# A change to a kernel

A Trainium2 kernel in raw Bass. Each change is traced through the code before it is run; then its result is given, and at the end why.

## The inputs

From the reference program:

~~~python
D_MODEL = 1024
BATCH = 1
SEQ = 256
DEPTH = 1
D_MIX = 2 * D_MODEL
EPS = 1e-6
NEG_INF = -1e30
ATT_WIDTH = D_MIX // 4
ATT_HEAD_DIM = 64
ATT_HEADS = ATT_WIDTH // ATT_HEAD_DIM
MOBA_BLOCK = 256
MOBA_TOPK = 3
MOBA_Q_CHUNK = 32
SSM_WIDTH = D_MIX // 2
SSM_HEAD_DIM = 64
SSM_HEADS = SSM_WIDTH // SSM_HEAD_DIM
SSM_GROUPS = 2
SSM_STATE = 128
SSM_CONV = 4
SSM_CHUNK = 128
SSM_CONV_DIM = SSM_WIDTH + 2 * SSM_GROUPS * SSM_STATE
MLSTM_WIDTH = D_MIX // 4
MLSTM_HEAD_DIM = 128
MLSTM_HEADS = MLSTM_WIDTH // MLSTM_HEAD_DIM
MLSTM_CONV = 4
MLSTM_CHUNK = 128
FFN_HIDDEN = 11 * D_MODEL // 4
FFN_CONV = 3
PROJ_SIZES = (ATT_WIDTH, ATT_WIDTH, ATT_WIDTH,
              SSM_WIDTH, SSM_CONV_DIM, SSM_HEADS,
              2 * MLSTM_WIDTH, MLSTM_WIDTH, MLSTM_WIDTH,
              MLSTM_HEADS, MLSTM_HEADS)
P_IN = sum(PROJ_SIZES)
kernel_name = "hybrid_moba_ssd_mlstm_convglu"
~~~

The reference program's inputs, by name, type and shape:

~~~text
x: float32 [1, 256, 1024]
norm1_w: float32 [1, 1024]
w_in: float32 [1, 1024, 6168]
q_norm_w: float32 [1, 64]
k_norm_w: float32 [1, 64]
ssm_conv_w: float32 [1, 4, 1536]
ssm_conv_b: float32 [1, 1536]
ssm_dt_bias: float32 [1, 16]
ssm_a_log: float32 [1, 16]
ssm_d: float32 [1, 16]
ssm_norm_w: float32 [1, 1024]
mlstm_conv_w: float32 [1, 4, 1024]
mlstm_conv_b: float32 [1, 1024]
mlstm_i_bias: float32 [1, 4]
mlstm_f_bias: float32 [1, 4]
mlstm_norm_w: float32 [1, 512]
w_out: float32 [1, 2048, 1024]
norm2_w: float32 [1, 1024]
ffn_w_up: float32 [1, 1024, 5632]
ffn_conv_w: float32 [1, 3, 2816]
ffn_conv_b: float32 [1, 2816]
ffn_w_down: float32 [1, 2816, 1024]
~~~

## The kernel

This version passes the check below. Parts that the changes do not touch are left out, as marked.

~~~python
from contextlib import ExitStack
import concourse.bass as bass
from concourse import mybir
F32 = mybir.dt.float32
F32R = mybir.dt.float32r
ACT = mybir.ActivationFunctionType
ALU = mybir.AluOpType
AX = mybir.AxisListType
P = 128
EPS = 1e-6
NEG = -1e30
def build(nc, A, out):
    _, T, D = A["x"].shape
    NT = T // P
    KD = D // P
    AW, DH = D // 2, 64
    AH = AW // DH
    SW = D
    SH, NG = SW // 64, 2
    MW = D // 2
    MH = MW // P
    FH = A["ffn_w_down"].shape[1]
    FC = FH // P
    FJ = FC // 2
    GC = 512
    SCALE_A = DH ** -0.5
# ... lines 27 to 29 left out
    o_z = 3 * AW
    o_xbc = o_z + SW
    o_dt = o_xbc + SW + 2 * NG * P
    o_mqk = o_dt + SH
    o_mv = o_mqk + 2 * MW
    o_mo = o_mv + MW
# ... lines 36 to 46 stand in the diff
    with ExitStack() as ctx:
        def sb(name, shape, dt=F32):
            return ctx.enter_context(nc.sbuf_tensor(name, shape, dt))
        def sem(name):
            return ctx.enter_context(nc.semaphore(name))
        x_sb = sb("x_sb", [P, NT, D])
        wraw = sb("wraw", [P, NR, 2048])
        whi = sb("whi", [P, NR, 2048], F32R)
        wlo = sb("wlo", [P, NR, 2048], F32R)
        hT_hi = sb("hT_hi", [P, KD, T], F32R)
        hT_lo = sb("hT_lo", [P, KD, T], F32R)
        mixT_hi = sb("mixT_hi", [P, 8, T], F32R)
        mixT_lo = sb("mixT_lo", [P, 8, T], F32R)
        xn = sb("xn", [P, NT, D])
        stat = sb("stat", [P, 40])
        par = sb("par", [P, P + 4 * FC + 2])
# ... lines 63 to 78 stand in the diff
        junk = acc[:, :, :, :].rearrange("p a b t -> p (a b t)")
# ... lines 80 to 101 stand in the diff
        xw_b = sb("xw_b", [P, 1056])
        ktok = xw_b[:, 0:512].rearrange("p (h e) -> p h e", h=MH)
# ... lines 104 to 118 left out
        pj = [ctx.enter_context(nc.psum_tensor(f"pj{i}", [P, 1024], F32)) for i in range(2)]
        mx = [ctx.enter_context(nc.psum_tensor(f"mx{i}", [P, 1024], F32)) for i in range(2)]
        bank = [mx[0][:, 0:512], mx[0][:, 512:1024], mx[1][:, 0:512], mx[1][:, 512:1024]]
# ... lines 122 to 125 left out
        C_DT, C_LD, C_DTE, C_EL = (0, 16), (32, 48), 64, 80
        C_G, C_ENM, C_WI = (96, 100), (104, 108), 112
        p_n1, p_n2, p_scw, p_scb, p_mcw, p_mcb, p_mn, p_sn = 0, 8, 16, 64, 76, 108, 116, 120
        p_fcw, p_fcb, p_qn = P, P + 3 * FC, P + 4 * FC
# ... lines 130 to 143 stand in the diff
        block = ctx.enter_context(nc.Block())
# ... lines 145 to 175 left out
        def _(sp):
# ... lines 177 to 230 left out
            sp.dma_start(out[0, 0:P, :], x_sb[:, 0, :]).then_inc(s.out_done, 16)
            for half in range(2):
                cs = slice(half * 512, (half + 1) * 512)
# ... lines 234 to 240 stand in the diff
            def const(ins):
                n[0] += 1
                ins.then_inc(s.consts, 1)
                pool.wait_ge(s.consts, n[0])
            const(pool.memset(ident[:, :], 0.0))
            const(pool.affine_select(out=ident[:, :], in_=ident[:, :], compare_op=ALU.not_equal, fill=1.0, base=0,
                                     pattern=[[-1, P]], channel_multiplier=1))
            for c0, c1 in ((16, 32), (36, 64)):
# ... lines 249 to 260 stand in the diff
            const(pool.affine_select(out=cmask[:, P:384], in_=cmask[:, P:384], compare_op=ALU.is_ge, fill=NEG, base=P,
                                     pattern=[[-1, T]], channel_multiplier=1))
            const(pool.memset(mrow[:, :], 0.0))
            assert n[0] == NCONST
            pool.wait_ge(s.w_exp, MH * NT)
            wv = Wm_b[:, 0:1024].rearrange("p (a t) -> p a t", t=P)
# ... lines 267 to 282 stand in the diff
                if slot is None:
                    slot, count = u % NR, landed(u)
                act.wait_ge(wdma[slot], count)
                if not isinstance(u, int) or u >= NR:
                    act.wait_ge(s.unit_done, u - NR + 1)
                nc.scalar.copy(whi[:, slot, :], wraw[:, slot, :]).then_inc(s.hi_done, 1)
# ... lines 289 to 300 stand in the diff
                    for i in range(2):
# ... lines 302 to 327 left out
            def rows_exps():
                act.wait_ge(s.rows_mx, 1)
                nc.scalar.activation(r_dec[:, 0:P], ld[:, 0:P], ACT.Exp, bias=ld[:, P - 1:P], scale=-1.0).then_inc(s.rows_ex, 1)
                nc.scalar.activation(r_dec[:, P:T], ld[:, P:T], ACT.Exp).then_inc(s.rows_ex, 1)
                nc.scalar.activation(r_enm, r_enm, ACT.Exp, scale=-1.0).then_inc(s.rows_ex, 1)
# ... lines 333 to 339 stand in the diff
                        nc.scalar.activation(Wm[:, h, c, :], mb[:, h, c, :], ACT.Exp, scale=-1.0,
                                             bias=cols[:, C_G[c] + h:C_G[c] + h + 1]).then_inc(s.w_exp, 1)
            def bc_copy():
                act.wait_ge(s.bc_ps, 2)
                nc.scalar.copy(cb_b[:, :], bank[0]).then_inc(s.bc_copied, 1)
                nc.scalar.copy(btok[:, :, :].rearrange("p g n -> p (g n)"), bank[1][:, 0:NG * P]).then_inc(s.bc_copied, 1)
            def st_copy():
# ... lines 347 to 355 stand in the diff
                               pj[G_MV % 2][:, :].rearrange("p (c h d) -> p c h d", c=NT, h=MH)).then_inc(s.mv_ready, 1)
            def cst_copy():
                act.wait_ge(s.cst_ps, 1)
                nc.scalar.copy(four_of(Cst), four).then_inc(s.cst_copied, 1)
# ... lines 360 to 372 stand in the diff
            def mo_evac():
                group_computed(G_MO)
                nc.scalar.activation(so, pj[G_MO % 2][:, :].rearrange("p (c n) -> p c n", c=NT), ACT.Sigmoid).then_inc(s.mo_ready, 1)
            def z_evac(i):
# ... lines 377 to 395 stand in the diff
            def m_norm(c):
                act.wait_ge(s.h_ready, c + 1)
# ... lines 398 to 401 left out
            def y_norm():
                for c in range(NT):
# ... lines 404 to 406 left out
                    for g in range(NG):
                        nc.scalar.activation(junk[:, g * GC:(g + 1) * GC], xn[:, c, g * GC:(g + 1) * GC], ACT.Square,
# ... lines 409 to 419 stand in the diff
                    at(2 * g + 3 + b, conv_act, g, b)
            at(3, w_exp)
# ... lines 422 to 448 stand in the diff
            transposed_hi(s.hT_ps, s.hi_T, hT_hi, p_n1, 4)
            split(1)
            act.wait_ge(s.small_in, 16 * 8)
# ... lines 452 to 457 stand in the diff
            row_norm([(s.x2_ready, 1), (s.x2_ready, 2)], s.ssq2, s.ms2, s.rt2, 4)
            transposed_hi(s.h2_ps, s.h2_hi, hT_hi, p_n2, 4)
# ... lines 460 to 490 left out
        def _(dve):
            n = [0]
            def mark(ins):
                n[0] += 1
                ins.then_inc(s.vec, 1)
            def settled():
                dve.wait_ge(s.vec, n[0])
            def link(ins):
                mark(ins)
                settled()
            def heads(ap, k):
                return ap.unsqueeze(2).to_broadcast([P, ap.shape[1], k])
            def split(u, slot=None):
                if slot is None:
                    slot = u % NR
# ... lines 506 to 520 stand in the diff
                    for i in range(2):
# ... lines 522 to 546 left out
            def rows_scans():
# ... lines 548 to 556 left out
                link(nc.vector.tensor_tensor(mstart[:, :], r_cumf[:, P - 1:P], mrow[:, P - 1:P], ALU.add))
                link(nc.vector.tensor_tensor_scan(mrow[:, P:T], ones[0:4, :], r_g[:, P:T], mstart[:, 0:1], ALU.mult, ALU.max))
# ... lines 559 to 567 stand in the diff
                    for i in range(2):
# ... lines 569 to 571 left out
                        ins = nc.vector.scalar_tensor_tensor(out=acc[:, b, i, back:T], in0=pj[g % 2][:, k * T:(k + 1) * T - back],
# ... lines 573 to 591 left out
            def inter_evac():
                dve.wait_ge(s.inter_ps, 1)
                for g in range(NG):
                    cs = slice(g * GC, (g + 1) * GC)
                    mark(nc.vector.tensor_tensor(xw_b[:, cs].rearrange("p (h d) -> p h d", h=8),
                                                 bank[2 + g].rearrange("p (h d) -> p h d", h=8),
# ... lines 598 to 613 stand in the diff
                    nc.vector.tensor_tensor(seg[:, j % 2, c, :, :], seg[:, j % 2, c, :, :], cb, ALU.mult).then_inc(s.mt_ready, 1)
# ... lines 615 to 653 left out
            def m_gate(c):
                dve.wait_ge(s.mnorm_rt, c + 1)
                dve.wait_ge(s.mo_ready, 1)
                st = stat[:, 8 + 4 * c:12 + 4 * c]
                link(nc.vector.reciprocal(st, st))
# ... lines 659 to 677 stand in the diff
                nc.vector.tensor_scalar(sums[:, h, 2:4], sums[:, h, 0:2], -SCALE_A, None, ALU.mult).then_inc(s.p_masked, 1)
            def p_scale(h):
# ... lines 680 to 686 stand in the diff
                nc.vector.tensor_tensor(mixT_lo[:, r, :], bank[3][:, 0:T], mixT_hi[:, r, :].bitcast(F32),
                                        ALU.subtract).then_inc(s.att_lo, 1)
# ... lines 689 to 693 left out
            def y_scale():
# ... lines 695 to 697 left out
                link(nc.vector.reciprocal(stat[:, 20:24], stat[:, 20:24]))
                for c in range(NT):
# ... lines 700 to 711 stand in the diff
                    at(2 * g + 2 + b, conv_taps, g, b)
            for c in range(NT):
                for half in range(2):
# ... lines 715 to 747 stand in the diff
            transposed_lo(s.hi_T, s.lo_T, hT_hi, hT_lo, p_n1, 4)
            split(1)
# ... lines 750 to 764 stand in the diff
                for back in (1, 2):
                    if back == 2:
                        dve.wait_ge(s.gtap, i * 2 + 2)
                    for k in range(2):
                        ins = nc.vector.scalar_tensor_tensor(out=acc[:, 0, k, back:T], in0=pj[b][:, k * T:(k + 1) * T - back],
# ... lines 770 to 803 left out
        def _(pe):
            def products(ps, a_hi, a_lo, b_hi, b_lo, start, stop, shared=False):
                pe_mm = nc.tensor.matmul
                pe_mm(ps, a_hi, b_hi, start=start, stop=False, skip_group_check=shared)
                pe_mm(ps, a_hi, b_lo, start=False, stop=False, skip_group_check=shared)
                return pe_mm(ps, a_lo, b_hi, start=False, stop=stop, skip_group_check=shared)
# ... lines 810 to 819 left out
            def tokens_first(ps, slot, half):
                for k in range(4):
                    kk = half * 4 + k
                    w = slice(k * 512, (k + 1) * 512)
                    for t in range(NT):
                        q = slice(t * P, (t + 1) * P)
# ... lines 826 to 835 stand in the diff
                                           whi[:, slot, w], wlo[:, slot, w], first and k == 0, last and k == 1)
                return ins
            def transpose(dst, src, k=P):
                return nc.tensor.transpose(dst, src, ident[0:k, 0:k])
# ... lines 840 to 852 stand in the diff
                transpose(pj[1][:, P:P + 4 * FC + 2], prow2, 4 * FC + 2).then_inc(s.par_T, 1)
# ... lines 854 to 859 left out
            def cols_turn():
# ... lines 861 to 866 left out
                for col, src in ((C_G[0], r_g[:, lo]), (C_G[1], r_g[:, hi]), (C_ENM[0], r_enm[:, lo]), (C_ENM[1], r_enm[:, hi]),
                                 (C_WI, r_wi[:, hi])):
# ... lines 869 to 876 stand in the diff
                pe.wait_ge(s.w_exp, MH * NT)
# ... lines 878 to 904 left out
            def ld_out(j):
# ... lines 906 to 914 stand in the diff
                if j == 0:
# ... lines 916 to 957 left out
            def num1():
# ... lines 959 to 978 stand in the diff
                    pe.wait_ge(s.p_masked, h - 1)
                hp = slice(64 * (h % 2), 64 * (h % 2) + 64)
# ... lines 981 to 983 left out
            def pT_out(h):
                pe.wait_ge(s.p_scaled, 2 * h + 2)
                if h == 0:
                    pe.wait_ge(s.nu_part, 2)
# ... lines 988 to 994 stand in the diff
                pe.wait_ge(s.av_ready, 1)
# ... lines 996 to 1003 stand in the diff
                for b in range(2):
# ... lines 1005 to 1014 left out
            def at(slot, job, *args):
                jobs.setdefault(slot, []).append((job, args))
# ... lines 1017 to 1029 left out
            at(14, cst)
            at(15, scores, 1)
# ... lines 1032 to 1054 stand in the diff
                    pe.wait_ge(s.par_cols, 2)
# ... lines 1056 to 1062 stand in the diff
                    kind(pj[g % 2], u % NR, half).then_inc(s.unit_done, 1)
                for job, args in jobs.get(u, []):
                    job(*args)
            def mix(kc):
                if 4 <= kc < 12:
# ... lines 1068 to 1090 stand in the diff
                pe.wait_ge(s.lo_done, unit + 1)
                rows_times_pair(mx, [gT_hi[:, b, k, :] for k in range(2)], [gT_lo[:, b, k, :] for k in range(2)],
# ... lines 1093 to 1125 left out
    arrays, args = {}, {}
# ... lines 1127 to 1129 left out
        args[name] = nc.dram_tensor(f"in_{name}", a.shape, _mybir.dt.from_np(a.dtype), kind="ExternalInput").ap()
# ... lines 1131 to 1135 left out
~~~

## The check

Each version is built for the chip and then run in the instruction-level simulator with its race detector on. The run must end, and the outputs must be finite and agree with the reference within bounds. A version can fail by a data race, a semaphore race, a deadlock, NaN or inf, wrong values, a read of memory that it has not written, or a refusal by the build. The simulator fills memory that was never written with NaN and refuses most reads of bytes that still belong to an earlier tile. The race detector takes semaphore waits and drains, with what follows from them, as order. Queue order serves between TensorE's matmuls and transposes, except in the row-tile case below; on another engine it does not order a compute instruction's write after an earlier compute instruction's read, whatever the distance. It also counts as data races, when nothing orders them, two engines on one PSUM bank and 32-partition quadrant, reads included; two matmuls from different row tiles of one tiling mode into one bank and quadrant; and two Pool instructions in which different Q7 cores both read or both write the same 16 partitions, the cores being counted from each operand's start partition. A wait on an engine's compute instruction covers its earlier compute instructions. Most reads of SBUF or PSUM bytes last written under another tensor's name are refused, padding included.

## Change 1, to the kernel above

~~~diff
--- before.py
+++ after.py
@@ -36,11 +36,10 @@
     o_if = o_mo + MW
     w_in, w_out = A["w_in"][0], A["w_out"][0]
     w_up, w_down = A["ffn_w_up"][0], A["ffn_w_down"][0]
-    GROUPS = [o_xbc, o_xbc + GC, o_xbc + 2 * GC, o_mqk, o_mqk + GC, o_mv, 0, AW, 2 * AW, o_mo, o_z, o_z + GC]
+    GROUPS = [o_xbc, o_xbc + GC, o_xbc + 2 * GC, o_mqk, o_mqk + GC, o_mv, 0, AW, o_mo, 2 * AW, o_z, o_z + GC]
     NCONV = 5
-    G_MV, G_AQ, G_AK, G_AV, G_MO, G_Z = 5, 6, 7, 8, 9, 10
-    CHANNELS_FIRST = (0, 1, 2, 3, 4, G_AQ, G_AK)
-    OUT_PAIRS = [0, 2, 12, 14, 4, 6, 8, 10]
+    G_MV, G_AQ, G_AK, G_MO, G_AV, G_Z = 5, 6, 7, 8, 9, 10
+    OUT_PAIRS = [0, 12, 14, 2, 4, 6, 8, 10]
     U_OUT = 2 * len(GROUPS)
     U_FFN = U_OUT + len(OUT_PAIRS)
     NR = 3
@@ -63,16 +62,20 @@
         ident = sb("ident", [P, P])
         cmask = sb("cmask", [P, 384])
         ones = sb("ones", [16, P])
-        ind = sb("ind", [P, P])
+        one_hot = sb("one_hot", [16, 16], F32R)
         bias3 = sb("bias3", [P, 4])
         expa = sb("expa", [16, 1])
         Dbc = sb("Dbc", [P, SH])
         ld = sb("ld", [16, T])
+        ld_hi = sb("ld_hi", [16, T], F32R)
+        ld_lo = sb("ld_lo", [16, T], F32R)
+        mrow_hi = sb("mrow_hi", [4, T], F32R)
+        mrow_lo = sb("mrow_lo", [4, T], F32R)
         mrow = sb("mrow", [4, T])
         mstart = sb("mstart", [4, 1])
         cols = sb("cols", [P, 6 * 16 + 5 * 4])
-        msr = sb("msr", [16, 2, T])
         sums = sb("sums", [P, AH, 8])
+        sums2 = sb("sums2", [P, 2, NT * AH])
         vaug = sb("vaug", [P, NT, MH, VA])
         mqkT = sb("mqkT", [P, 8, T])
         acc = sb("acc", [P, 2, 2, T])
@@ -80,22 +83,20 @@
         xbcT = sb("xbcT", [P, 12, T])
         qkT = xbcT
         v_att = xbcT[:, 8:12, :].rearrange("p c t -> p (c t)").rearrange("p (c n) -> p c n", c=NT)
-        sel_so = sb("sel_so", [P, 2048])
-        sel = sel_so[0:16, :].rearrange("r (h m) -> r h m", m=P)
-        so = sel_so[:, 0:1024].rearrange("p (c n) -> p c n", c=NT)
-        selh = sel_so[0:16, 1024:2048].rearrange("r (c m) -> r c m", m=P)
+        so_b = sb("so_b", [P, 1024])
+        so = so_b[:, :].rearrange("p (c n) -> p c n", c=NT)
         seg_b = sb("seg_b", [P, 2048])
         seg = seg_b[:, :].rearrange("p (a c h l) -> p a c h l", a=2, c=NT, h=4)
         prow1, prow2 = seg_b[:, 0:P], seg_b[0:4 * FC + 2, P:2 * P]
         w24 = seg_b[:, 2 * P:2 * P + KD * 68].rearrange("p (k n) -> p k n", k=KD)
-        pr = seg_b[:, 0:3 * 384].rearrange("p (a n) -> p a n", a=3)
-        pT = seg_b[:, 3 * 384:5 * 384].rearrange("p (a n) -> p a n", a=2)
+        pr = seg_b[:, 0:5 * 384].rearrange("p (a n) -> p a n", a=5)
         xdt_b = sb("xdt_b", [P, 2048])
         xdt = xdt_b[:, :].rearrange("p (c n) -> p c n", c=NT)
+        pT = xdt_b[:, 0:4 * 384].rearrange("p (a n) -> p a n", a=4)
         r_u, r_e, r_v, r_l = (xdt_b[0:16, i * 512:(i + 1) * 512].rearrange("r (a t) -> r a t", a=2) for i in range(4))
         sz_b = sb("sz_b", [P, 2048])
         sz = sz_b[:, :].rearrange("p (c n) -> p c n", c=NT)
-        sqT = sz_b[:, :].rearrange("p (c t) -> p c t", c=8)
+        qk_rows = sz_b[:, :].rearrange("p (i n) -> p i n", i=2)
         r_li, r_cumf, r_g, r_enm, r_wi = (sz_b[0:4, i * T:(i + 1) * T] for i in range(5))
         r_dec = sz_b[0:16, 5 * T:6 * T]
         r_dta = sz_b[0:16, 6 * T:7 * T]
@@ -130,14 +131,14 @@
         names = """x_in0 x_in1 norm_in par_in small_in consts wdma0 wdma1 wdma2 hi_done lo_done unit_done
             par_T par_cols ssq1 ms1 rt1 xn_rows hT_ps hi_T lo_T w24_hi w24_lo small_ps
             rows_abs rows_e rows_v rows_l expa_r rows_mx rows_ex rows_sc cols_ps cols_ready
-            mb_ps w_exp w_sel vec conv_base conv_done conv_act mv_ready mo_ready av_ready z_ready qk_raw
+            mb_ps w_exp w_sel vec conv_base conv_done conv_act mv_ready mo_ready av_ready z_ready
             xs_ps xs_done bc_ps bc_copied st_ps st_copied inter_ps inter_done
-            ldb_ps seg_raw seg_masked seg_exp mt_ready y_ps y_added
+            one_hot_ready ldb_ps seg_exp seg_masked mt_ready y_ps y_added
             kt_ps ktok_ready sc_ps sw_ready cst_ps cst_copied num0_ps nu_part int1_ps int1_done num1_ps
-            h_ready mnorm_sq mnorm_ssq mnorm_rt ml_rows mlT_ps mlT_hi mlT_lo selh_ready
-            ams_ps ams_rt ams_r abc_ps qk_normed s_ps p_masked p_exp p_scaled pT_ps pT_copied o_ps att_hi att_lo
+            h_ready mnorm_sq mnorm_ssq mnorm_rt ml_rows mlT_ps mlT_hi mlT_lo rows_hi rows_lo
+            qk_sq qk_ms qk_rt qk_rows qkT_ps qk_normed s_ps p_masked p_exp p_scaled pT_ps pT_copied o_ps att_hi att_lo
             yg_ready yg_ssq yg_ms yg_rt ssm_rows ssmT_ps ssmT_hi ssmT_lo
-            x2_ready ssq2 ms2 rt2 x2_rows h2_ps h2_hi h2_lo
+            x2_ps x2_ready ssq2 ms2 rt2 x2_rows h2_ps h2_hi h2_lo
             gbase gtap gconv gact gprod ghi glo last_ps res_ready out_done""".split()
         s = type("Signals", (), {name: sem(name) for name in names})
         wdma = [s.wdma0, s.wdma1, s.wdma2]
@@ -234,7 +235,7 @@
                 sp.wait_ge(s.res_ready, 3 + half)
                 sp.dma_start(out[0, P:T, cs], x_sb[:, 1, cs]).then_inc(s.out_done, 16)
             sp.wait_ge(s.out_done, 16 * 3)
-        NCONST = 15
+        NCONST = 10
         @block.gpsimd
         def _(pool):
             n = [0]
@@ -249,12 +250,6 @@
                 const(pool.memset(w24[:, :, c0:c1], 0.0))
             const(pool.memset(ones[:, :], 1.0))
             const(pool.memset(vaug[:, :, :, P:VA], 1.0))
-            const(pool.memset(sel, 0.0))
-            const(pool.affine_select(out=sel, in_=sel, compare_op=ALU.not_equal, fill=1.0, base=0,
-                                     pattern=[[1, 16], [0, P]], channel_multiplier=-1))
-            const(pool.memset(ind[:, :], 0.0))
-            for half in range(2):
-                const(pool.memset(ind[64 * half:64 * half + 64, half:P:18], 1.0 / DH))
             const(pool.memset(cmask[:, :], 0.0))
             const(pool.affine_select(out=cmask[:, 0:P], in_=cmask[:, 0:P], compare_op=ALU.is_ge, fill=NEG, base=0,
                                      pattern=[[-1, P]], channel_multiplier=1))
@@ -267,16 +262,10 @@
             pool.affine_select(out=wv, in_=wv, compare_op=ALU.is_ge, fill=0.0, base=0,
                                pattern=[[0, MH * NT], [1, P]], channel_multiplier=-1).then_inc(s.w_sel, 1)
             for j in range(4):
-                pool.wait_ge(s.seg_raw, NT * (j + 1))
+                pool.wait_ge(s.seg_exp, 4 * NT * (j + 1))
                 gv = seg_b[:, (j % 2) * 1024:(j % 2 + 1) * 1024].rearrange("p (a l) -> p a l", l=P)
-                pool.affine_select(out=gv, in_=gv, compare_op=ALU.is_ge, fill=NEG, base=0,
+                pool.affine_select(out=gv, in_=gv, compare_op=ALU.is_ge, fill=0.0, base=0,
                                    pattern=[[0, 8], [1, P]], channel_multiplier=-1).then_inc(s.seg_masked, 1)
-                if j == 3:
-                    pool.memset(selh, 0.0).then_inc(s.selh_ready, 1)
-                    pool.wait_ge(s.selh_ready, 1)
-                    sv = selh.rearrange("r c (h m) -> r c h m", h=2)
-                    pool.affine_select(out=sv, in_=sv, compare_op=ALU.not_equal, fill=1.0, base=0,
-                                       pattern=[[2, 8], [1, 2], [0, 64]], channel_multiplier=-1).then_inc(s.selh_ready, 1)
         @block.scalar
         def _(act):
             def split(u, slot=None, count=None):
@@ -289,12 +278,11 @@
             def row_norm(ready, ssq, ms, rt, col):
                 for t in range(NT):
                     act.wait_ge(*ready[t])
-                    if t:
-                        act.wait_ge(ssq, t)
                     nc.scalar.activation(junk, x_sb[:, t, :], ACT.Square,
                                          accum_out=stat[:, col + t:col + t + 1]).then_inc(ssq, 1)
-                act.wait_ge(ms, 1)
-                nc.scalar.activation(stat[:, col + 2:col + 4], stat[:, col + 2:col + 4], ACT.Sqrt).then_inc(rt, 1)
+                    act.wait_ge(ms, t + 1)
+                    r = stat[:, col + 2 + t:col + 3 + t]
+                    nc.scalar.activation(r, r, ACT.Sqrt).then_inc(rt, 1)
             def transposed_hi(ps_sem, hi_sem, dst, pcol, banks):
                 for b in range(banks):
                     act.wait_ge(ps_sem, b + 1)
@@ -333,7 +321,7 @@
                 nc.scalar.activation(r_wi[:, P:T], mrow[:, P:T], ACT.Exp, bias=mstart[:, 0:1], scale=-1.0).then_inc(s.rows_ex, 1)
             def w_exp():
                 act.wait_ge(s.mb_ps, 1)
-                act.wait_ge(s.cols_ready, 1)
+                act.wait_ge(s.cols_ready, 3)
                 mb = mx[1][:, :].rearrange("p (h c t) -> p h c t", h=MH, c=NT)
                 for h in range(MH):
                     for c in range(NT):
@@ -347,9 +335,13 @@
                 act.wait_ge(s.st_ps, 1)
                 nc.scalar.copy(st_b[:, :], mx[1][:, :]).then_inc(s.st_copied, 1)
             def seg_exp(j):
-                act.wait_ge(s.seg_masked, j + 1)
-                half = seg_b[:, (j % 2) * 1024:(j % 2 + 1) * 1024]
-                nc.scalar.activation(half, half, ACT.Exp).then_inc(s.seg_exp, 1)
+                act.wait_ge(s.ldb_ps, j + 1)
+                if j >= 2:
+                    act.wait_ge(s.y_ps, j - 1)
+                for c in range(NT):
+                    for h in range(4):
+                        nc.scalar.activation(seg[:, j % 2, c, h, :], mx[0][:, h * T + c * P:h * T + (c + 1) * P], ACT.Exp,
+                                             bias=cols[:, C_LD[c] + 4 * j + h:C_LD[c] + 4 * j + h + 1]).then_inc(s.seg_exp, 1)
             def mv_copy():
                 group_computed(G_MV)
                 nc.scalar.copy(vaug[:, :, :, 0:P],
@@ -360,13 +352,21 @@
             def nu0_copy():
                 act.wait_ge(s.num0_ps, 1)
                 nc.scalar.copy(four_of(nu[:, 0, :, :]), four).then_inc(s.nu_part, 1)
-            def qk_evac(g):
+            def rows_split():
+                act.wait_ge(s.rows_mx, 1)
+                nc.scalar.copy(ld_hi[:, :], ld[:, :]).then_inc(s.rows_hi, 1)
+                nc.scalar.copy(mrow_hi[:, :], mrow[:, :]).then_inc(s.rows_hi, 1)
+            def qk_square(g):
                 group_computed(g)
-                i = g - G_AQ
-                src = pj[g % 2][:, :].rearrange("p (c t) -> p c t", c=4)
-                nc.scalar.activation(sqT[:, 4 * i:4 * i + 4, :], src, ACT.Square).then_inc(s.qk_raw, 1)
-                nc.scalar.activation(qkT[:, 4 * i:4 * i + 4, :], src, ACT.Copy,
-                                     scale=par[:, p_qn + i:p_qn + i + 1]).then_inc(s.qk_raw, 1)
+                nc.scalar.activation(qk_rows[:, g - G_AQ, :], pj[g % 2][:, :], ACT.Square).then_inc(s.qk_sq, 1)
+            def qk_root(i):
+                act.wait_ge(s.qk_ms, i + 1)
+                r = sums2[:, i, :]
+                nc.scalar.activation(r, r, ACT.Sqrt).then_inc(s.qk_rt, 1)
+            def qk_evac(i):
+                act.wait_ge(s.qkT_ps, i + 1)
+                nc.scalar.activation(qkT[:, 4 * i:4 * i + 4, :], mx[0][:, :].rearrange("p (c t) -> p c t", c=4), ACT.Copy,
+                                     scale=par[:, p_qn + i:p_qn + i + 1]).then_inc(s.qk_normed, 1)
             def av_copy():
                 group_computed(G_AV)
                 nc.scalar.copy(v_att, pj[G_AV % 2][:, :].rearrange("p (c n) -> p c n", c=NT)).then_inc(s.av_ready, 1)
@@ -377,19 +377,16 @@
                 group_computed(G_Z + i)
                 nc.scalar.activation(sz[:, :, i * GC:(i + 1) * GC],
                                      pj[(G_Z + i) % 2][:, :].rearrange("p (c n) -> p c n", c=NT), ACT.Silu).then_inc(s.z_ready, 1)
-            def ams_sqrt():
-                act.wait_ge(s.ams_ps, 1)
-                nc.scalar.activation(msr[:, 0, :], bank[0][0:16, 0:T], ACT.Sqrt, bias=stat[0:16, 36:37]).then_inc(s.ams_rt, 1)
             def p_exp(h):
                 act.wait_ge(s.p_masked, h + 1)
                 for t, (a, b) in enumerate(((0, P), (P, 384))):
-                    nc.scalar.activation(pr[:, h % 3, a:b], pr[:, h % 3, a:b], ACT.Exp, scale=SCALE_A,
+                    nc.scalar.activation(pr[:, h % 5, a:b], pr[:, h % 5, a:b], ACT.Exp, scale=SCALE_A,
                                          bias=sums[:, h, 2 + t:3 + t], accum_out=sums[:, h, 4 + t:5 + t]).then_inc(s.p_exp, 1)
             def pT_copy(h):
                 act.wait_ge(s.pT_ps, h + 1)
-                if h >= 2:
-                    act.wait_ge(s.o_ps, h - 1)
-                nc.scalar.copy(pT[:, h % 2, :], bank[2][:, 0:384]).then_inc(s.pT_copied, 1)
+                if h >= 4:
+                    act.wait_ge(s.o_ps, h - 3)
+                nc.scalar.copy(pT[:, h % 4, :], bank[2][:, 0:384]).then_inc(s.pT_copied, 1)
             def att_hi(r):
                 act.wait_ge(s.o_ps, 2 * r + 2)
                 nc.scalar.copy(mixT_hi[:, r, :], bank[3][:, 0:T]).then_inc(s.att_hi, 1)
@@ -409,11 +406,14 @@
                                              accum_out=stat[:, 16 + 2 * c + g:17 + 2 * c + g]).then_inc(s.yg_ssq, 1)
                 act.wait_ge(s.yg_ms, 1)
                 nc.scalar.activation(stat[:, 20:24], stat[:, 20:24], ACT.Sqrt).then_inc(s.yg_rt, 1)
-            jobs = {}
+            jobs, first_jobs = {}, {}
             def at(slot, job, *args):
                 jobs.setdefault(slot, []).append((job, args))
+            def first_at(slot, job, *args):
+                first_jobs.setdefault(slot, []).append((job, args))
             at(0, rows_softplus)
             at(1, rows_exps)
+            at(1, rows_split)
             for g in range(NCONV):
                 for b in range(2):
                     at(2 * g + 2 + b, conv_base, g, b)
@@ -422,27 +422,33 @@
             at(9, bc_copy)
             at(10, st_copy)
             at(12, mv_copy)
-            at(14, qk_evac, G_AQ)
-            at(16, qk_evac, G_AK)
             for j in range(4):
-                at(12 + 2 * j, seg_exp, j)
+                at(11 + 2 * j, seg_exp, j)
+            at(14, qk_square, G_AQ)
+            at(15, qk_root, 0)
+            at(16, qk_evac, 0)
+            at(16, qk_square, G_AK)
+            at(17, qk_root, 1)
+            at(18, qk_evac, 1)
             at(15, cst_copy)
             at(17, nu0_copy)
-            at(18, ams_sqrt)
-            at(18, av_copy)
+            at(18, mo_evac)
             at(19, m_norm, 0)
-            at(20, mo_evac)
+            at(20, av_copy)
             at(22, z_evac, 0)
-            at(24, z_evac, 1)
+            first_at(24, z_evac, 1)
             for r in range(4):
-                for job in (p_exp, pT_copy):
-                    for h in (2 * r, 2 * r + 1):
-                        at(21 + r, job, h)
-                at(21 + r, att_hi, r)
+                for h in (2 * r, 2 * r + 1):
+                    at(19 + r, p_exp, h)
+                first_at(23 + r, att_hi, r)
             at(22, m_norm, 1)
-            at(25, transposed_hi, s.mlT_ps, s.mlT_hi, mixT_hi[:, 4:8, :], p_mn, 2)
+            for h in range(AH):
+                at(21 + h // 2, pT_copy, h)
+            at(24, transposed_hi, s.mlT_ps, s.mlT_hi, mixT_hi[:, 4:8, :], p_mn, 2)
             at(25, y_norm)
             at(27, transposed_hi, s.ssmT_ps, s.ssmT_hi, hT_hi, p_sn, 4)
+            act.wait_ge(s.consts, 2)
+            nc.scalar.copy(one_hot[:, :], ident[0:16, 0:16]).then_inc(s.one_hot_ready, 1)
             row_norm([(s.x_in0, 16), (s.x_in1, 16)], s.ssq1, s.ms1, s.rt1, 0)
             split(0)
             act.wait_ge(s.par_cols, 1)
@@ -452,6 +458,8 @@
             act.wait_ge(s.consts, NCONST)
             nc.scalar.copy(w24hi, w24).then_inc(s.w24_hi, 1)
             for u in range(U_FFN):
+                for job, args in first_jobs.get(u, []):
+                    job(*args)
                 split(u + 2)
                 for job, args in jobs.get(u, []):
                     job(*args)
@@ -506,15 +514,16 @@
                 dve.wait_ge(s.hi_done, u + 1)
                 nc.vector.tensor_tensor(wlo[:, slot, :], wraw[:, slot, :], whi[:, slot, :].bitcast(F32),
                                         ALU.subtract).then_inc(s.lo_done, 1)
-            def row_norm(ssq, ms, rt, rows, col):
-                dve.wait_ge(ssq, NT)
-                nc.vector.tensor_scalar(stat[:, col + 2:col + 4], stat[:, col:col + 2], 1.0 / D, EPS,
-                                        ALU.mult, ALU.add).then_inc(ms, 1)
-                dve.wait_ge(rt, 1)
-                link(nc.vector.reciprocal(stat[:, col + 2:col + 4], stat[:, col + 2:col + 4]))
+            def row_norm(ssq, ms, rt, rows, col, before=None):
                 for t in range(NT):
-                    nc.vector.tensor_scalar(xn[:, t, :], x_sb[:, t, :], stat[:, col + 2 + t:col + 3 + t], None,
-                                            ALU.mult).then_inc(rows, 1)
+                    if before:
+                        before(t)
+                    r = stat[:, col + 2 + t:col + 3 + t]
+                    dve.wait_ge(ssq, t + 1)
+                    nc.vector.tensor_scalar(r, stat[:, col + t:col + t + 1], 1.0 / D, EPS, ALU.mult, ALU.add).then_inc(ms, 1)
+                    dve.wait_ge(rt, t + 1)
+                    link(nc.vector.reciprocal(r, r))
+                    nc.vector.tensor_scalar(xn[:, t, :], x_sb[:, t, :], r, None, ALU.mult).then_inc(rows, 1)
             def transposed_lo(hi_sem, lo_sem, dst_hi, dst_lo, pcol, banks):
                 for b in range(banks):
                     dve.wait_ge(hi_sem, 2 * b + 2)
@@ -559,9 +568,15 @@
                 nc.vector.tensor_tensor(r_enm, r_cumf, mrow[:, :], ALU.add).then_inc(s.rows_mx, 1)
                 dve.wait_ge(s.rows_ex, 4)
                 nc.vector.tensor_tensor(r_dec[:, 0:P], r_dec[:, 0:P], r_u[:, 0, 0:P], ALU.mult).then_inc(s.rows_sc, 1)
+            def rows_split():
+                dve.wait_ge(s.rows_hi, 2)
+                nc.vector.tensor_tensor(ld_lo[:, :], ld[:, :], ld_hi[:, :].bitcast(F32), ALU.subtract).then_inc(s.rows_lo, 1)
+                nc.vector.tensor_tensor(mrow_lo[:, :], mrow[:, :], mrow_hi[:, :].bitcast(F32), ALU.subtract).then_inc(s.rows_lo, 1)
             def cols_copy():
                 dve.wait_ge(s.cols_ps, 1)
-                nc.vector.tensor_copy(cols[:, :], bank[0][:, 0:116]).then_inc(s.cols_ready, 1)
+                nc.vector.tensor_scalar(cols[:, C_LD[0]:C_DTE], bank[0][:, C_LD[0]:C_DTE], -1.0, None, ALU.mult).then_inc(s.cols_ready, 1)
+                nc.vector.tensor_copy(cols[:, 0:C_LD[0]], bank[0][:, 0:C_LD[0]]).then_inc(s.cols_ready, 1)
+                nc.vector.tensor_copy(cols[:, C_DTE:116], bank[0][:, C_DTE:116]).then_inc(s.cols_ready, 1)
             def conv_taps(g, b):
                 dve.wait_ge(s.conv_base, 4 * g + 2 * b + 2)
                 for back in (1, 2, 3):
@@ -598,16 +613,8 @@
                                                  heads(cols[:, C_EL + 8 * g:C_EL + 8 * g + 8], 64), ALU.mult))
                 settled()
                 nc.vector.tensor_tensor(xn[:, 1, :], xn[:, 1, :], xw_b[:, 0:1024], ALU.add).then_inc(s.inter_done, 1)
-            def seg_raw(j):
-                dve.wait_ge(s.ldb_ps, j + 1)
-                if j >= 2:
-                    dve.wait_ge(s.y_ps, j - 1)
-                for c in range(NT):
-                    ps = mx[0][:, :].rearrange("p (h t) -> p h t", h=4)[:, :, c * P:(c + 1) * P]
-                    nc.vector.tensor_tensor(seg[:, j % 2, c, :, :], ps, heads(cols[:, C_LD[c] + 4 * j:C_LD[c] + 4 * j + 4], P),
-                                            ALU.subtract).then_inc(s.seg_raw, 1)
             def mt(j):
-                dve.wait_ge(s.seg_exp, j + 1)
+                dve.wait_ge(s.seg_masked, j + 1)
                 dve.wait_ge(s.bc_copied, 2)
                 for c in range(NT):
                     cb = cbT[:, j // 2, c, :].unsqueeze(1).to_broadcast([P, 4, P])
@@ -659,19 +666,25 @@
                 nv = nu[:, c, :, 0:P]
                 link(nc.vector.tensor_tensor(nv, nv, heads(st, P), ALU.mult))
                 nc.vector.tensor_tensor(nv, nv, so[:, c, :].rearrange("p (h d) -> p h d", h=MH), ALU.mult).then_inc(s.ml_rows, 1)
-            def ams_recip():
-                dve.wait_ge(s.ams_rt, 1)
-                nc.vector.reciprocal(msr[:, 1, :], msr[:, 0, :]).then_inc(s.ams_r, 1)
+            def qk_ssq(i):
+                dve.wait_ge(s.qk_sq, i + 1)
+                r = sums2[:, i, :]
+                link(nc.vector.tensor_reduce(r, qk_rows[:, i, :].rearrange("p (a d) -> p a d", d=DH), AX.X, ALU.add))
+                nc.vector.tensor_scalar(r, r, 1.0 / DH, EPS, ALU.mult, ALU.add).then_inc(s.qk_ms, 1)
             def qk_scale(i):
-                dve.wait_ge(s.abc_ps, i + 1)
-                dve.wait_ge(s.qk_raw, 2 * i + 2)
-                q = qkT[:, 4 * i:4 * i + 4, :]
-                nc.vector.tensor_tensor(q, q, mx[0][:, :].rearrange("p (c t) -> p c t", c=4), ALU.mult).then_inc(s.qk_normed, 1)
+                dve.wait_ge(s.qk_rt, i + 1)
+                r = sums2[:, i, :]
+                link(nc.vector.reciprocal(r, r))
+                nc.vector.tensor_tensor(qk_rows[:, i, :].rearrange("p (a d) -> p a d", d=DH),
+                                        pj[(G_AQ + i) % 2][:, :].rearrange("p (a d) -> p a d", d=DH), heads(r, DH),
+                                        ALU.mult).then_inc(s.qk_rows, 1)
             def p_mask(h):
                 dve.wait_ge(s.s_ps, h + 1)
-                if h >= 3:
-                    dve.wait_ge(s.pT_ps, h - 2)
-                p = pr[:, h % 3, :]
+                if h >= 5:
+                    dve.wait_ge(s.pT_ps, h - 4)
+                elif h == 2:
+                    dve.wait_ge(s.y_ps, 4)
+                p = pr[:, h % 5, :]
                 link(nc.vector.tensor_tensor(p, bank[h % 2][:, 0:384], cmask[:, :], ALU.add))
                 mark(nc.vector.tensor_reduce(sums[:, h, 0:1], p[:, 0:P], AX.X, ALU.max))
                 link(nc.vector.tensor_reduce(sums[:, h, 1:2], p[:, P:384], AX.X, ALU.max))
@@ -680,7 +693,7 @@
                 dve.wait_ge(s.p_exp, 2 * h + 2)
                 link(nc.vector.reciprocal(sums[:, h, 6:8], sums[:, h, 4:6]))
                 for t, (a, b) in enumerate(((0, P), (P, 384))):
-                    p = pr[:, h % 3, a:b]
+                    p = pr[:, h % 5, a:b]
                     nc.vector.tensor_scalar(p, p, sums[:, h, 6 + t:7 + t], None, ALU.mult).then_inc(s.p_scaled, 1)
             def att_lo(r):
                 dve.wait_ge(s.att_hi, r + 1)
@@ -700,12 +713,15 @@
                     for g in range(NG):
                         y = xn[:, c, g * GC:(g + 1) * GC]
                         nc.vector.tensor_scalar(y, y, stat[:, 20 + 2 * c + g:21 + 2 * c + g], None, ALU.mult).then_inc(s.ssm_rows, 1)
-            jobs = {}
+            jobs, first_jobs = {}, {}
             def at(slot, job, *args):
                 jobs.setdefault(slot, []).append((job, args))
+            def first_at(slot, job, *args):
+                first_jobs.setdefault(slot, []).append((job, args))
             at(0, params)
             at(0, rows_softplus)
             at(0, rows_scans)
+            at(1, rows_split)
             at(2, cols_copy)
             for g in range(NCONV):
                 for b in range(2):
@@ -715,33 +731,31 @@
                     at(7, xs_evac, c, half)
             at(11, inter_evac)
             for j in range(4):
-                at(11 + 2 * j, seg_raw, j)
                 at(12 + 2 * j, mt, j)
                 at(14 + 2 * j, y_add, j)
             at(13, ktok_evac)
             at(14, sw_evac, 0)
             at(16, sw_evac, 1)
+            for i in range(2):
+                at(14 + 2 * i, qk_ssq, i)
+                at(15 + 2 * i, qk_scale, i)
             at(18, m_rows, 0)
             at(19, m_ssq, 0)
-            at(18, ams_recip)
-            at(19, qk_scale, 0)
             at(19, int1_evac)
-            at(20, qk_scale, 1)
             at(21, nu1_evac)
             at(21, m_rows, 1)
             for r in range(4):
                 for job in (p_mask, p_scale):
                     for h in (2 * r, 2 * r + 1):
-                        at(21 + r, job, h)
-                at(22 + r, att_lo, r)
+                        at(19 + r, job, h)
+                first_at(23 + r, att_lo, r)
             at(21, m_gate, 0)
             at(22, m_ssq, 1)
             at(23, m_gate, 1)
-            at(25, transposed_lo, s.mlT_hi, s.mlT_lo, mixT_hi[:, 4:8, :], mixT_lo[:, 4:8, :], p_mn, 2)
+            at(24, transposed_lo, s.mlT_hi, s.mlT_lo, mixT_hi[:, 4:8, :], mixT_lo[:, 4:8, :], p_mn, 2)
             at(25, y_gate)
             at(25, y_scale)
             at(27, transposed_lo, s.ssmT_hi, s.ssmT_lo, hT_hi, hT_lo, p_sn, 4)
-            mark(nc.vector.memset(stat[:, 36:37], EPS))
             row_norm(s.ssq1, s.ms1, s.rt1, s.xn_rows, 0)
             norm1_param()
             split(0)
@@ -750,15 +764,19 @@
             dve.wait_ge(s.w24_hi, 1)
             nc.vector.tensor_tensor(w24lo, w24, w24hi.bitcast(F32), ALU.subtract).then_inc(s.w24_lo, 1)
             for u in range(U_FFN):
+                for job, args in first_jobs.get(u, []):
+                    job(*args)
                 split(u + 2)
                 for job, args in jobs.get(u, []):
                     job(*args)
-            def add_rows(src, sem_):
-                for t in range(NT):
-                    nc.vector.tensor_tensor(x_sb[:, t, :], x_sb[:, t, :], src[t][:, :], ALU.add).then_inc(sem_, 1)
-            dve.wait_ge(s.unit_done, U_FFN)
-            add_rows(pj, s.x2_ready)
-            row_norm(s.ssq2, s.ms2, s.rt2, s.x2_rows, 4)
+            def add_mix(t):
+                if t == 0:
+                    dve.wait_ge(s.x2_ps, 1)
+                else:
+                    dve.wait_ge(s.unit_done, U_FFN)
+                nc.vector.tensor_tensor(x_sb[:, t, :], x_sb[:, t, :], pj[t][:, :], ALU.add).then_inc(s.x2_ready, 1)
+                dve.wait_ge(s.x2_ready, t + 1)
+            row_norm(s.ssq2, s.ms2, s.rt2, s.x2_rows, 4, add_mix)
             transposed_lo(s.h2_hi, s.h2_lo, hT_hi, hT_lo, p_n2, 4)
             def gate_taps(i, b):
                 dve.wait_ge(s.gbase, i * 2 + 2)
@@ -826,10 +844,12 @@
                         ins = products(ps[:, t * 512:(t + 1) * 512], hT_hi[:, kk, q], hT_lo[:, kk, q],
                                        whi[:, slot, w], wlo[:, slot, w], kk == 0, kk == KD - 1)
                 return ins
-            def rows_times_pair(dst, a_hi, a_lo, slot, first, last):
-                for t in range(NT):
-                    q = slice(t * P, (t + 1) * P)
-                    for k in range(2):
+            def rows_times_pair(dst, a_hi, a_lo, slot, first, last, ready=None):
+                for k in range(2):
+                    if ready:
+                        ready(k)
+                    for t in range(NT):
+                        q = slice(t * P, (t + 1) * P)
                         for half in range(2):
                             w = slice(k * 1024 + half * 512, k * 1024 + (half + 1) * 512)
                             ins = products(dst[t][:, half * 512:(half + 1) * 512], a_hi[k][:, q], a_lo[k][:, q],
@@ -840,13 +860,12 @@
             def mm(dst, a, b, start=True, stop=True):
                 return nc.tensor.matmul(dst, a, b, start=start, stop=stop)
             def turn_rows(rows_sem, ps_sem):
-                pe.wait_ge(rows_sem, NT)
-                for b in range(4):
-                    for i in range(2):
-                        for t in range(NT):
-                            c = 2 * b + i
-                            ins = transpose(bank[b][:, i * T + t * P:i * T + (t + 1) * P], xn[:, t, c * P:(c + 1) * P])
-                    ins.then_inc(ps_sem, 1)
+                for t in range(NT):
+                    pe.wait_ge(rows_sem, t + 1)
+                    for c in range(KD):
+                        ins = transpose(bank[c // 2][:, (c % 2) * T + t * P:(c % 2) * T + (t + 1) * P], xn[:, t, c * P:(c + 1) * P])
+                        if t == NT - 1 and c % 2:
+                            ins.then_inc(ps_sem, 1)
             def params_turn():
                 pe.wait_ge(s.par_in, 16 * 13)
                 transpose(pj[1][:, 0:P], prow1)
@@ -869,8 +888,12 @@
                     ins = transpose(bank[0][:, col:col + 4], src, 4)
                 ins.then_inc(s.cols_ps, 1)
             def m_rows_out():
+                pe.wait_ge(s.rows_lo, 2)
+                pe.wait_ge(s.one_hot_ready, 1)
                 for h in range(MH):
-                    ins = mm(mx[1][:, h * T:(h + 1) * T], sel[0:4, h, :], mrow[:, :])
+                    w = one_hot[0:4, h:h + 1].to_broadcast([4, P])
+                    mm(mx[1][:, h * T:(h + 1) * T], w, mrow_hi[:, :], True, False)
+                    ins = mm(mx[1][:, h * T:(h + 1) * T], w, mrow_lo[:, :], False, True)
                 ins.then_inc(s.mb_ps, 1)
             def xs_turn():
                 pe.wait_ge(s.conv_act, 4)
@@ -906,9 +929,13 @@
                 if j == 0:
                     pe.wait_ge(s.bc_copied, 2)
                 else:
-                    pe.wait_ge(s.seg_raw, NT * j)
+                    pe.wait_ge(s.seg_exp, 4 * NT * j)
+                if j == 3:
+                    pe.wait_ge(s.qk_normed, 1)
                 for h in range(4):
-                    ins = mm(mx[0][:, h * T:(h + 1) * T], sel[:, 4 * j + h, :], ld[:, :])
+                    w = one_hot[:, 4 * j + h:4 * j + h + 1].to_broadcast([16, P])
+                    mm(mx[0][:, h * T:(h + 1) * T], w, ld_hi[:, :], True, False)
+                    ins = mm(mx[0][:, h * T:(h + 1) * T], w, ld_lo[:, :], False, True)
                 ins.then_inc(s.ldb_ps, 1)
             def y_out(j):
                 pe.wait_ge(s.mt_ready, NT * (j + 1))
@@ -959,20 +986,14 @@
                 pe.wait_ge(s.int1_done, 1)
                 pe.wait_ge(s.y_added, 4)
                 four_mm(lambda h: sw[:, 1, h, :], lambda h: vaug[:, 1, h, 0:P + 1], s.num1_ps)
-            def ams():
-                pe.wait_ge(s.seg_raw, 2 * 4)
-                pe.wait_ge(s.qk_raw, 4)
-                for c in range(8):
-                    ins = mm(bank[0][0:16, 0:T], ind[:, 16 * c:16 * c + 16], sqT[:, c, :], c == 0, c == 7)
-                ins.then_inc(s.ams_ps, 1)
-            def abc(i):
-                pe.wait_ge(s.ams_r, 1)
-                pe.wait_ge(s.selh_ready, 2)
-                if i == 1:
-                    pe.wait_ge(s.qk_normed, 1)
+            def qk_turn(i):
+                pe.wait_ge(s.qk_rows, i + 1)
+                pe.wait_ge(s.seg_exp, 4 * NT * (3 + i))
                 for c in range(4):
-                    ins = mm(mx[0][:, c * T:(c + 1) * T], selh[:, 4 * i + c, :], msr[:, 1, :])
-                ins.then_inc(s.abc_ps, 1)
+                    for t in range(NT):
+                        ins = transpose(mx[0][:, c * T + t * P:c * T + (t + 1) * P],
+                                        qk_rows[:, i, t * 512 + c * P:t * 512 + (c + 1) * P])
+                ins.then_inc(s.qkT_ps, 1)
             def s_out(h):
                 pe.wait_ge(s.qk_normed, 2)
                 if h >= 2:
@@ -988,7 +1009,7 @@
                 else:
                     pe.wait_ge(s.pT_copied, h)
                 for i in range(3):
-                    ins = transpose(bank[2][:, i * P:(i + 1) * P], pr[:, h % 3, i * P:(i + 1) * P])
+                    ins = transpose(bank[2][:, i * P:(i + 1) * P], pr[:, h % 5, i * P:(i + 1) * P])
                 ins.then_inc(s.pT_ps, 1)
             def o_out(h):
                 pe.wait_ge(s.pT_copied, h + 1)
@@ -996,8 +1017,8 @@
                 if h >= 2:
                     pe.wait_ge(s.att_lo, h // 2)
                 o = bank[3][64 * (h % 2):64 * (h % 2) + 64, :]
-                mm(o[:, 0:T], v_att[:, 0, 64 * h:64 * h + 64], pT[:, h % 2, 0:T], True, False)
-                mm(o[:, P:T], v_att[:, 1, 64 * h:64 * h + 64], pT[:, h % 2, T:384], False, True).then_inc(s.o_ps, 1)
+                mm(o[:, 0:T], v_att[:, 0, 64 * h:64 * h + 64], pT[:, h % 4, 0:T], True, False)
+                mm(o[:, P:T], v_att[:, 1, 64 * h:64 * h + 64], pT[:, h % 4, T:384], False, True).then_inc(s.o_ps, 1)
             def ml_turn():
                 pe.wait_ge(s.ml_rows, NT)
                 pe.wait_ge(s.p_masked, AH)
@@ -1032,23 +1053,27 @@
             at(16, num0)
             at(18, int1)
             at(20, num1)
-            at(17, ams)
-            at(18, abc, 0)
-            at(19, abc, 1)
+            at(15, qk_turn, 0)
+            at(17, qk_turn, 1)
             for r in range(4):
-                at(20 + r, s_out, 2 * r)
-                at(20 + r, s_out, 2 * r + 1)
-                for job in (pT_out, o_out):
-                    for h in (2 * r, 2 * r + 1):
-                        at(21 + r, job, h)
-            at(24, ml_turn)
+                at(18 + r, s_out, 2 * r)
+                at(18 + r, s_out, 2 * r + 1)
+            for r in range(5):
+                if r < 4:
+                    at(21 + r, pT_out, 2 * r)
+                if r > 0:
+                    at(21 + r, o_out, 2 * r - 2)
+                    at(21 + r, o_out, 2 * r - 1)
+                if r < 4:
+                    at(21 + r, pT_out, 2 * r + 1)
+            at(23, ml_turn)
             at(26, ssm_turn)
             pe.wait_ge(s.consts, 2)
             pe.wait_ge(s.norm_in, 16)
             transpose(pj[1][:, 0:8], prow1[0:8, :], 8).then_inc(s.par_T, 1)
             turn_rows(s.xn_rows, s.hT_ps)
             read_by = [(s.conv_done, 2 * g + 2) for g in range(NCONV)] + [
-                (s.mv_ready, 1), (s.qk_raw, 2), (s.qk_raw, 4), (s.av_ready, 1), (s.mo_ready, 1), (s.z_ready, 1), (s.z_ready, 2)]
+                (s.mv_ready, 1), (s.qk_rows, 1), (s.qk_rows, 2), (s.mo_ready, 1), (s.av_ready, 1), (s.z_ready, 1), (s.z_ready, 2)]
             for u in range(U_OUT):
                 g, half = divmod(u, 2)
                 if half == 0 and g == 1:
@@ -1056,7 +1081,7 @@
                 if half == 0 and g >= 2:
                     pe.wait_ge(*read_by[g - 2])
                 pe.wait_ge(s.lo_done, u + 1)
-                kind = channels_first if g in CHANNELS_FIRST else tokens_first
+                kind = channels_first if g < NCONV else tokens_first
                 if g == 0:
                     channels_first(pj[0], u, half, s.lo_T).then_inc(s.unit_done, 1)
                 else:
@@ -1068,23 +1093,40 @@
                     return hT_hi[:, kc - 4, :], hT_lo[:, kc - 4, :]
                 c = kc if kc < 4 else kc - 8
                 return mixT_hi[:, c, :], mixT_lo[:, c, :]
-            for i, kc in enumerate(OUT_PAIRS):
+            def mix_ready(kc):
+                if kc < 4:
+                    pe.wait_ge(s.att_lo, kc + 1)
+                elif kc < 12:
+                    pe.wait_ge(s.ssmT_lo, kc - 4 + 1)
+                else:
+                    pe.wait_ge(s.mlT_lo, kc - 12 + 1)
+            for i, kc in enumerate(OUT_PAIRS[:-2]):
                 u = U_OUT + i
                 if i == 0:
                     for g in (-2, -1):
                         pe.wait_ge(*read_by[g])
-                if kc < 4:
-                    pe.wait_ge(s.att_lo, kc + 2)
-                elif kc < 12:
-                    pe.wait_ge(s.ssmT_lo, kc - 4 + 2)
-                else:
-                    pe.wait_ge(s.mlT_lo, kc - 12 + 2)
                 pe.wait_ge(s.lo_done, u + 1)
                 parts = [mix(kc), mix(kc + 1)]
-                rows_times_pair(pj, [a for a, _ in parts], [b for _, b in parts], u % NR, i == 0,
-                                i == len(OUT_PAIRS) - 1).then_inc(s.unit_done, 1)
+                rows_times_pair(pj, [a for a, _ in parts], [b for _, b in parts], u % NR, i == 0, False,
+                                lambda k: mix_ready(kc + k)).then_inc(s.unit_done, 1)
                 for job, args in jobs.get(u, []):
                     job(*args)
+            for t in range(NT):
+                for i in (-2, -1):
+                    kc, u = OUT_PAIRS[i], U_FFN + i
+                    if t == 0:
+                        mix_ready(kc + 1)
+                        pe.wait_ge(s.lo_done, u + 1)
+                    for k in range(2):
+                        a_hi, a_lo = mix(kc + k)
+                        for half in range(2):
+                            w = slice(k * 1024 + half * 512, k * 1024 + (half + 1) * 512)
+                            ins = products(pj[t][:, half * 512:(half + 1) * 512], a_hi[:, t * P:(t + 1) * P], a_lo[:, t * P:(t + 1) * P],
+                                           whi[:, u % NR, w], wlo[:, u % NR, w], False, i == -1 and k == 1)
+                    if i == -1 and t == 0:
+                        ins.then_inc(s.x2_ps, 1)
+                    elif t == 1:
+                        ins.then_inc(s.unit_done, 1)
             turn_rows(s.x2_rows, s.h2_ps)
             def down(i, b, slot, unit, first=False, last=False):
                 pe.wait_ge(s.glo, i + 1)
~~~

### Trace

1. Hunks in order.
- GROUPS swaps `o_mo` and `2 * AW`, so G_MO=8 and G_AV=9. Q and K become tokens-first. OUT_PAIRS is reordered.
- Buffers: `one_hot`, `ld_hi/lo`, `mrow_hi/lo` and `sums2` are new. `ind`, `msr`, `sel` and `selh` go. `pr` has 5 slots in `seg_b`, `pT` has 4 slots in `xdt_b`, and `qk_rows` is on `sz_b`.
- Pool: 5 constants go (15 to 10). The mask now follows the exponential, with fill 0.
- ACT: per-row `row_norm`, `seg_exp` from PSUM with bias, `rows_split`, `qk_square/root/evac`, new slots and `first_jobs`.
- DVE: `cols_copy` in three parts, `qk_ssq/scale`, `p_mask` with modulus 5, and `add_mix`.
- PE: one-hot broadcasts, `qk_turn`, new slots for `s_out` and `o_out`, and per-row ends of the output projection.

2. Constants. The calls left are ident 2, w24 2, ones 1, vaug 1, cmask 3 and mrow 1, in all 10. `NCONST = 10` agrees with the assert.

3. One-hot rows. Is `one_hot` written before its read? ACT copies `ident[0:16, 0:16]` after `consts` 2, and PE waits `one_hot_ready` 1. `rows_lo` 2 covers both low parts, and each low part waits `rows_hi` 2. In `m_rows_out` each head's start/stop pair ends before the next head's start in the same bank, so no partial sum is lost. The F32R operands are written as F32R, the high parts and `one_hot` by the copies and the low parts by the subtractions.

4. `cols_copy`. C_LD spans 32 to 64, which equals `C_LD[0]:C_DTE`, and it is negated for use as the bias. ACT waits `cols_ready` 3 in `w_exp` at slot 3, before `seg_exp(0)` at slot 11. `xs_turn` waits `conv_act` 4, which follows DVE work issued after all three copies, so it is ordered after them whatever unprinted `cols_ready` waits remain.

5. `seg_exp` counts. It makes NT·4 = 8 increments per j. The pool waits `4 * NT * (j + 1)` = 8, 16, 24, 32. `ld_out(j)` waits 8j. Reuse of a half waits `y_ps` j-1. Those agree. Could the unmasked upper triangle overflow to inf before the select writes 0? The decay inputs are not printed. So this stays a possibility and no more.

6. Q/K path. `qk_square(6)` runs in ACT slot 14 after units 12 and 13. DVE `qk_ssq(0)` is in slot 14, ACT `qk_root(0)` in slot 15, DVE `qk_scale(0)` in slot 15, PE `qk_turn(0)` in slot 15 (after `seg_exp` 24), and ACT `qk_evac(0)` in slot 16. `ld_out(3)` waits `qk_normed` 1 and `qk_turn(1)` waits `seg_exp` 32, so `mx[0]` alternates safely. `pj[0]` is next written by unit 16, which waits `read_by[6]` = `qk_rows` 1. `sums2` is [P, 2, 16] and 1024/64 = 16, so the shapes agree. `z_evac(0)` overwrites `sz_b` after ACT has waited `qkT_ps` 2.

7. `pr` on `seg_b`. Slots 0 and 1 lie in 0:768, seg half 0, last read by `y_out(2)`. `y_add(2)` in DVE slot 18 must follow that product, though its wait line is left out. Slot 2 (768:1152) crosses into half 1 and waits `y_ps` 4.

8. Attention schedule: can the five-slot ring and the slots be met in order? The lines:
- PE `s_out(h)`, for h ≥ 2: `pe.wait_ge(s.p_masked, h - 1)`.
- DVE `p_mask(h)`: `dve.wait_ge(s.s_ps, h + 1)`, and `if h >= 5: dve.wait_ge(s.pT_ps, h - 4)`. It ends in one `.then_inc(s.p_masked, 1)`.
- PE `pT_out(h)` increments `pT_ps` once.

First trips: `s_out(0)` and `s_out(1)` in PE slot 18 wait for `qk_normed` 2. DVE slot 19 does `p_mask(0)` and `p_mask(1)`. In PE slot 19 `s_out(2)` waits `p_masked` 1 and `s_out(3)` waits 2, and both are met. In PE slot 20 `num1` waits `y_added` 4, which `y_add(3)`, registered ahead of the masks in DVE slot 20, supplies. Then `s_out(4)` waits 3 and `s_out(5)` waits 4, from `p_mask(2)` and `p_mask(3)`, which need no `pT_ps`. All are met.

PE slot 21: the first loop registers `at(18 + r, s_out, ...)` with r=3, that is `s_out(6)` and `s_out(7)`. The second loop registers `at(21 + r, pT_out, 2 * r)` with r=0 afterwards. `jobs.setdefault(slot, []).append` keeps that order, so the queue holds s_out(6), s_out(7), pT_out(0), pT_out(1).

`s_out(6)` waits `p_masked` 5, given by `p_mask(4)` in DVE slot 21 (h=4 has no ring wait). `s_out(7)` waits `p_masked` 6, which is `p_mask(5)`. `p_mask(5)` waits `pT_ps` 1. Only `pT_out(0)` gives that first increment, and it stands behind `s_out(7)` on the PE queue.

9. Does anything break that cycle? `p_masked` cannot reach 6 otherwise: `p_exp(h)` waiting `h + 1` and the single increment show one per head, and DVE takes h in order 0 to 5. No earlier `pT_out` exists among the printed registrations, since its only loop starts at slot 21. A semaphore wait holds the instructions behind it on its engine's stream. The Trainium skill lets the PE pull only LDWEIGHTS ahead and keeps MATMULs in program order, so `pT_out(0)` cannot overtake. In the old code `s_out(3)` in slot 21 needed `p_masked` 2 and `p_mask(3)` needed `pT_ps` 1, so there was slack. Moving `s_out` three slots earlier while the ring grew by only two slots removes it.

10. Remaining places. `pT_copy(4)` waits `o_ps` 1, and `o_out(0)` stands in PE slot 22 before `pT_out(3)`, which is consistent. `z_evac(1)` needs only unit 23. `add_mix(0)` reads `pj[0]` after `x2_ps`, while PE goes on in `pj[1]`, which is other banks. `turn_rows` waits row by row and signals on the last t. Whether unprinted lines still use `CHANNELS_FIRST` cannot be told.

11. Weighing. The cycle between PE at `s_out(7)` (`p_masked` 6) and DVE at `p_mask(5)` (`pT_ps` 1) is met on every schedule. An overflow in `seg_exp` is only possible and depends on unseen data. No race was found before that point. The forecast is a deadlock in unit slot 21.

Verdict before the run: it deadlocks (chance of passing: 3 in 100).

### Result

The version deadlocked.

~~~text
DeadlockException: Deadlock detected!
simulate(): machine quiescent with 29 timeline(s) still parked — deadlock:
  core 0 I-1164: parked on SemWait { wait: SyncWait { sync_type: semaphore, id: 191, ant_name: Some("pT_ps"), wait_mode: sem_ge_imm, wait_value: Some(1), wait_reg: None }, receive_overhead_ns: 7 }
  core 0 I-128: parked on SemWait { wait: SyncWait { sync_type: semaphore, id: 110, ant_name: Some("lo_done"), wait_mode: sem_ge_imm, wait_value: Some(25), wait_reg: None }, receive_overhead_ns: 0 }
  core 0 I-2569: parked on SemWait { wait: SyncWait { sync_type: semaphore, id: 188, ant_name: Some("p_masked"), wait_mode: sem_ge_imm, wait_value: Some(6), wait_reg: None }, receive_overhead_ns: 29 }
[cut]
~~~

## Trying a fix

Steps 8 and 9 found it: DVE's I-1164 is `p_mask(5)` on `pT_ps` 1, PE's I-2569 is `s_out(7)` on `p_masked` 6. `s_out(7)` must follow `pT_out(0)`. Likely also needed: `att_lo` 4 before `ssm_turn`, since `att_lo(3)` now follows `y_scale`.

~~~diff
--- before.py
+++ after.py
@@ -1058,5 +1058,5 @@
             for r in range(4):
                 at(18 + r, s_out, 2 * r)
-                at(18 + r, s_out, 2 * r + 1)
+                at(18 + r + r // 3, s_out, 2 * r + 1)
             for r in range(5):
                 if r < 4:
@@ -1068,4 +1068,5 @@
                     at(21 + r, pT_out, 2 * r + 1)
             at(23, ml_turn)
+            at(26, pe.wait_ge, s.att_lo, 4)
             at(26, ssm_turn)
             pe.wait_ge(s.consts, 2)
~~~

`s_out(7)` now heads slot 22, after `pT_out(0)` and `pT_out(1)` and ahead of `pT_out(3)`, whose `pT_copied` 3 depends on `p_exp(7)`. `p_mask(5)` is freed by `pT_ps` 1. The wait for `att_lo` 4 needs `o_ps` 8 from slot 25, so it closes no cycle. Later hunks never ran; a race in unprinted lines remains the main risk. Chance of passing: 77 in 100.

The patched version passed the check.

The run confirms that the wait cycle is gone and that slots 22 to 31 complete; the patched version was not run on a chip. Moving `s_out(7)` cures the fault. The `att_lo` 4 wait rests on a guess at the left-out lines of `ssm_turn`, so "Likely also needed" stays unproven. If `ssm_turn` already has such a wait, the added line orders nothing new. The printed lines show no other place to mend.

## Why change 1 failed

A wait must not stand ahead, on one in-order queue, of the instruction that its own increment depends on. Here `at` appends, so the separate `s_out` loop, registered first, puts all eight scores ahead of `pT_out(0)`. Before the change one loop held both, with two scores ahead of it and a ring of three.

A chip would be expected to hang too (not run): the debugging page of the Trainium skill names unsatisfiable semaphore waits as a cause of hangs.

The trace in hindsight. The forecast was right, by the true cause. Steps 8 and 9 decided it: the append order in PE slot 21 set against the ring wait of `p_mask(5)`.

Step 9 is false in "Moving `s_out` three slots earlier": `at(20 + r, ...)` became `at(18 + r, ...)`, two slots. In heads, the scores queued ahead of `pT_out(0)` rose from two to eight, while `pr` went from three slots to five.

The patched version keeps `seg_exp` as it was, so step 5's overflow doubt is settled for the check's inputs only. Steps 4 and 7 rest partly on left-out lines, as does the z line of step 10 (`group_computed`). Step 10 did not weigh that `att_lo(3)` now comes after `y_scale`; whether `ssm_turn` has its own wait for it cannot be told from the printed lines.

To carry over. When a change lets a producer run further ahead in a ring, list the in-order queue of the engine that also frees the slots, and check, for each reuse of a slot, that the instruction that frees it stands before the first one whose wait needs that reuse.
